# A change to a kernel

A Trainium2 kernel in raw Bass. Each change is traced through the code before it is run; then its result is given, and at the end why.

## The inputs

From the reference program:

~~~python
D_MODEL = 1024
BATCH = 1
SEQ = 256
DEPTH = 1
N_MEM = 256
GRID_W = 64
EPS = 1e-6
ATT_HEADS = 8
ATT_KV_HEADS = 2
ATT_HEAD_DIM = 64
ATT_Q_DIM = ATT_HEADS * ATT_HEAD_DIM
ATT_KV_DIM = ATT_KV_HEADS * ATT_HEAD_DIM
ATT_BLOCK = 128
ROPE_THETA = 10000.0
ROPE_PAIRS_PER_AXIS = ATT_HEAD_DIM // 4
HG_HEADS = 4
HG_HEAD_K = 128
HG_HEAD_V = 128
HG_KEY_DIM = HG_HEADS * HG_HEAD_K
HG_VAL_DIM = HG_HEADS * HG_HEAD_V
HG_CHUNK = 32
MIX_WIDTH = ATT_Q_DIM + HG_VAL_DIM
IN_SPLITS = (ATT_Q_DIM, ATT_KV_DIM, ATT_KV_DIM, HG_KEY_DIM, HG_KEY_DIM, HG_KEY_DIM, HG_VAL_DIM, HG_VAL_DIM)
N_IN = ATT_Q_DIM + 2 * ATT_KV_DIM + 3 * HG_KEY_DIM + 2 * HG_VAL_DIM
X_HEADS = 4
X_HEAD_DIM = D_MODEL // X_HEADS
D_FF = 2816
CONV_W = 3
CHUNK = 64
Q_BLOCK = 128
RMS_EPS = 1e-6
MAX_STREAM_OFFSET_CHUNKS = 512
DA_HEADS = 8
DA_HEAD_DIM = 64
DA_QK_WIDTH = DA_HEADS * 2 * DA_HEAD_DIM
DA_V_DIM = 2 * DA_HEAD_DIM
DA_V_WIDTH = DA_HEADS * DA_V_DIM
MLA_HEADS = 8
MLA_Q_RANK = 384
MLA_KV_RANK = 256
def setup_inputs(seed=0):
    out = dict(first_inputs(seed))
    for name, value in second_inputs(seed + 1).items():
        if name != "x":
            out[name + "_2"] = value
    return out
def setup_inputs(seed=0):
    import zlib
    import numpy as np
    out = dict(_drawn_inputs(seed))
    spreads = {}
    factors = {'q_norm_g': 8.0,
     'k_norm_g': 6.89,
     'conv_b': 3.45,
     'lambda_q1_2': 64.0,
     'lambda_k1_2': 5.265,
     'lambda_q2_2': 36.04,
     'lambda_k2_2': 27.048,
     'da_subln_2': 13.831,
     'q_a_norm_2': 8.0,
     'kv_a_norm_2': 4.694,
     'ln_ffn_post_2': 2.782}
    for name, (base, spread) in spreads.items():
        noise = np.random.default_rng([zlib.crc32(name.encode()), seed]).standard_normal(out[name].shape)
        drawn = base * np.exp(spread * noise) if base else spread * noise
        out[name] = jnp.asarray(drawn.astype(out[name].dtype))
    for name, factor in factors.items():
        out[name] = (out[name] * factor).astype(out[name].dtype)
    return out
~~~

## The kernel

This version passes the check below. Parts that the changes do not touch are left out, as marked.

~~~python
from contextlib import ExitStack
import numpy as np
import concourse.bass as bass
from concourse import mybir
F32 = mybir.dt.float32
F32R = mybir.dt.float32r
I32 = mybir.dt.int32
ALU = mybir.AluOpType
ACT = mybir.ActivationFunctionType
AX = mybir.AxisListType
P = 128
S = 256
D = 1024
KT = D // P
R = S // P
EPS = 1e-6
ATT_HEADS, ATT_KV, ATT_DIM = 8, 2, 64
HG_HEADS, HG_DIM = 4, 128
X_HEADS, X_DIM = 4, 256
FF = 2816
FF_TILES = FF // P
# ... lines 22 to 25 left out
DA_HEADS, DA_DIM = 8, 64
MLA_HEADS, MLA_NOPE, MLA_ROPE = 8, 128, 64
MLA_QK = MLA_NOPE + MLA_ROPE
Q_RANK, KV_RANK = 384, 256
# ... lines 30 to 44 left out
COL_CONVW = 0
COL_CONVB = COL_CONVW + 3 * 2 * FF_TILES
# ... lines 47 to 65 left out
    half = DA_DIM // 2
    t[:, C_INV:C_QROW] = np.float32(1) / np.power(
        np.float32(ROPE_THETA), np.arange(half, dtype=np.float32) * np.float32(2.0 / DA_DIM))
# ... lines 69 to 76 left out
class Banks:
# ... lines 78 to 82 left out
    def take(self, pe, key, bank, readers=1):
# ... lines 84 to 94 left out
    def empty(self, key):
        bank, _, done = self.at[key]
        return self.emptied[bank], done
# ... lines 98 to 101 left out
def build(nc, a, out):
    ctx = ExitStack()
    with ctx:
# ... lines 105 to 113 left out
        B = [sb(f"b{i}", [P, R * D]) for i in range(10)]
        TA, TB = ([sb(n + part, [P, KT * S], F32R) for part in ("hi", "lo")] for n in ("ta", "tb"))
        cst = sb("cst", [P, C_END])
        masks = sb("masks", [P, LEVELS - 1, P])
        COL = sb("col", [P, COL_END])
# ... lines 119 to 136 left out
        def pair(T, at=0, k=KT, n=S):
# ... lines 138 to 140 left out
        hT1, memT, mixT, hTx, oxT, hTf1 = pair(TA), pair(TB), pair(TA), pair(TB), pair(TA), pair(TB)
# ... lines 142 to 146 left out
        NS = HG_HEADS * S
        QD, KD, FD = B[4], B[6], B[5]
        hq, kdiag = B[7][:, 0:NS], B[7][:, NS:2 * NS]
# ... lines 150 to 153 left out
        mem = v3(B[8], 0, R, D)
# ... lines 155 to 162 left out
        cq, ckv = v3(B[4], 0, R, Q_RANK), v3(B[4], R * Q_RANK, R, KV_RANK)
        kr, knT = v3(B[4], R * (Q_RANK + KV_RANK), R, P), v3(B[4], 0, KT, S)
        siga, sigb = v3(B[5], 0, R, D), v3(B[6], 0, R, D)
        merged = siga
# ... lines 167 to 184 left out
        banks = Banks([sem(f"filled{i}") for i in range(8)], [sem(f"emptied{i}") for i in range(8)])
# ... lines 186 to 238 left out
        def gain_at(name):
            return COL_GAIN + KT * GAINS.index(name)
        named = {}
        def s(name):
            if name not in named:
                named[name] = sem(name)
            return named[name]
# ... lines 246 to 291 left out
        def piece(name, src, k0=0):
# ... lines 293 to 353 left out
        def _(pe):
# ... lines 355 to 366 left out
            def turned_tiles(name):
                for m in range(4):
                    operand(2 * m, f"{name}.{m}")
            def tile_there(k):
                for key in waits_at.pop(k, ()):
                    pe.wait_ge(*banks.empty(key))
# ... lines 373 to 387 left out
            def gemm_rows(name, T, part=None, readers=1):
                _, _, k, n = chunks[index[name]]
                count = len(pieces_of[name])
                lo, end = {None: (0, count), 0: (0, count // 2), 1: (count // 2, count)}[part]
# ... lines 392 to 407 left out
            def cols_half(name, T, half, readers=1):
                key = f"{name}.{half}"
                for j in range(2):
# ... lines 411 to 414 left out
                    for i in range(KT):
                        tile_there(i)
                        mm = products(o, [t[:, i, :] for t in w], [t[:, i, :] for t in T], i == 0, i == KT - 1)
# ... lines 418 to 420 left out
            def turn(key, src, tiles, b, readers):
                banks.take(pe, key, b, readers)
                for j, k in enumerate(tiles):
                    for r in range(R):
                        mm = pe.transpose(bank[b][:, j * S + r * P:j * S + (r + 1) * P],
                                          src[:, r, k * P:(k + 1) * P], ident)
                mm.then_inc(banks.fill(key), 1)
            def turn_norm(name):
                pe.wait_ge(s(f"{name}_rows"), 2)
                for m in range(4):
                    turn(f"{name}.{m}", rows, [2 * m, 2 * m + 1], M[m], 2)
# ... lines 432 to 437 left out
            turn_norm("pre_mix_g")
            turned_tiles("pre_mix_g")
            for half in range(2):
# ... lines 441 to 451 stand in the diff
                return bass.AP(base.tensor, base.offset, [list(base.ap[0])] + dims)
            def level(n):
                pe.wait_ge(s("scan_dve"), SCAN_DVE[n])
# ... lines 455 to 457 left out
                for b in range(2):
                    key = f"level{n}.{b}"
                    banks.take(pe, key, M[b])
                    for j in range(4):
# ... lines 462 to 464 left out
                        if n == 0:
                            l, rhs = kdiag[:, at:at + P], hq[:, at:at + P]
                        elif n < LEVELS:
                            h = 1 << (n - 1)
                            l, rhs = kdiag[:, at:at + P], halves(QD, h, head, r)
                        else:
                            other = head * S + (1 - r) * P
                            l = KD[:, r * NS + at:r * NS + at + P]
                            rhs = QD[:, (1 - r) * NS + other:(1 - r) * NS + other + P]
# ... lines 474 to 487 left out
            after_level(2, (gemm_rows, "aq", hT1, 0))
            after_level(3, (gemm_rows, "aq", hT1, 1))
# ... lines 490 to 495 stand in the diff
                pe.wait_ge(*banks.empty(f"level8.{b}"))
            for r in range(R):
                pe.wait_ge(*banks.empty(f"hi.{r}"))
# ... lines 499 to 509 left out
            def attend(name, units, ready, scores, values, spans, fill=(), v_every=1, pv=None):
                turned = [u for u in range(units) if (u + 1) % v_every == 0]
                for step in range(units + 2):
# ... lines 513 to 534 left out
                    if step >= 2 and step - 2 in turned:
                        u = step - 2
                        n = turned.index(u)
                        pe.wait_ge(*banks.empty(f"{name}.t{u}"))
# ... lines 539 to 555 left out
            def ready1():
                for k in ("q1T.0", "q1T.1", "k1T", "akv.0", "akv.1"):
                    pe.wait_ge(*banks.empty(k))
            def scores1(h, o, r, n):
                lo = (h % 2) * ATT_DIM
# ... lines 561 to 585 left out
            def readyx():
                for c in range(2):
                    for half in range(2):
                        pe.wait_ge(*banks.empty(f"w_xq{c}.{half}"))
                        pe.wait_ge(*banks.empty(f"xkv{c}.{half}"))
                        pe.wait_ge(*banks.empty(f"xkv{2 + c}.{half}"))
# ... lines 592 to 663 left out
            for r in range(R):
                pe.wait_ge(*banks.empty(f"cq.{r}"))
                pe.wait_ge(*banks.empty(f"ckvr.{r}"))
# ... lines 667 to 683 left out
            def ready_da():
                for n in ("qaT", "kaT"):
                    for m in range(4):
                        pe.wait_ge(*banks.empty(f"{n}.{m}"))
                for n in ("va0", "va1"):
                    for r in range(R):
                        pe.wait_ge(*banks.empty(f"{n}.{r}"))
            def scores_da(u, o, r, n):
                h, lo = u // 2, (u % 2) * DA_DIM
                pe.matmul(o, qaT[lo:lo + DA_DIM, h, r * P:(r + 1) * P], kaT[lo:lo + DA_DIM, h, 0:n],
# ... lines 694 to 702 left out
            fill_da = []
            for n in ("ga0", "ga1", "gb0", "gb1"):
                for r in range(R):
                    fill_da.append((gemm_rows, (n, hT2, r)))
# ... lines 707 to 712 stand in the diff
                    o = bank[banks.at[key][0]][:, j * S:(j + 1) * S]
                    for i in range(Q_RANK // P):
                        mm = products(o, [t[:, i, j] for t in w], [t[:, i, :] for t in cqT],
# ... lines 716 to 718 left out
            def uq_ready():
                for k in ("cqT.0", "cqT.1", "ckvT"):
                    pe.wait_ge(*banks.empty(k))
# ... lines 722 to 736 left out
            def ukv_k(i):
                m, w = next_piece("ukv")
                for b in range(2):
                    key = f"ukv.{2 * i + b}"
                    banks.take(pe, key, next_g())
                    for j in range(2):
                        o = bank[banks.at[key][0]][:, j * S:(j + 1) * S]
                        for k in range(2):
                            mm = products(o, [t[:, k, 2 * b + j] for t in w], [t[:, k, :] for t in ckvT],
                                          k == 0, k == 1)
                    mm.then_inc(banks.fill(key), 1)
                piece_used(m, mm, key)
            def ukv_v(c):
                m, w = next_piece("ukv")
                for r in range(R):
                    key = f"ukv.v{c}{r}"
                    banks.take(pe, key, next_g())
                    for k in range(2):
                        mm = products(bank[banks.at[key][0]][:, :], [t[:, k, r * P:(r + 1) * P] for t in ckvT],
# ... lines 756 to 770 stand in the diff
            for m in range(2):
                turn(f"qrT.{m}", qr, [2 * m, 2 * m + 1], M[m], 1)
            def ready_mla():
                for k in [f"qrT.{m}" for m in range(2)] + ["krT"] + [f"ukv.{i}" for i in range(4)] + \
                        [f"ukv.v{c}{r}" for c in range(2) for r in range(R)] + \
                        [f"uq{c}.{i}" for c in range(2) for i in range(2)]:
                    pe.wait_ge(*banks.empty(k))
            def scores_mla(h, o, r, n):
                lo = (h % 2) * MLA_ROPE
                pe.matmul(o, qnT[:, h, r * P:(r + 1) * P], knT[:, h, 0:n], start=True, stop=False)
                pe.matmul(o, qrT[lo:lo + MLA_ROPE, h // 2, r * P:(r + 1) * P],
                               krT[lo:lo + MLA_ROPE, 0:n], start=False, stop=False)
# ... lines 783 to 790 left out
            def oa_ready():
                for m in range(4):
                    pe.wait_ge(*banks.empty(f"oaT.{m}"))
            attend("mla", MLA_HEADS, ready_mla, scores_mla, values_mla, (P, S),
                   fill=[(turn_oa, ()), (oa_ready, ())] +
                        [(gemm_rows, (f"w_proj_a_2{c}", oaT, r)) for c in range(2) for r in range(R)])
            for h in range(MLA_HEADS):
# ... lines 798 to 805 stand in the diff
                gemm_rows(f"w_o_2{c}", mergedT)
            ffn(2, hTf2, "ln_ffn_pre_2")
        @block.sync
        def _(sp):
            def load(name):
                _, w, k, n = chunks[index[name]]
                before = slot_before[name]
# ... lines 813 to 815 left out
                elif before is not None:
                    sp.wait_ge(*lo_done(pieces_of[before][-1]))
                sp.dma_start(weights(name), w.rearrange("(k p) n -> p k n", p=P)
                             ).then_inc(weights_in[slot_of[name]], 16)
            def load_ffn(f, gate, val, down, between):
                def up(i):
                    for j, (n, w) in enumerate((("gate", gate), ("val", val))):
# ... lines 823 to 832 left out
                before = chunks[:FFN1_AT] if f == 1 else chunks
# ... lines 834 to 843 left out
            def row_gain(name, before=None):
                if before is not None:
                    sp.wait_ge(s(before), 4)
# ... lines 847 to 856 left out
            for t, lo, src in COL_PARTS[0::2]:
                sp.dma_start(stage_col[t][lo:lo + src.shape[0], :], src).then_inc(s("col_in"), 16)
            load_all(names[:SLOTS])
            sp.dma_start(mem, a["mem"].rearrange("(r p) n -> p r n", p=P)).then_inc(s("mem_in"), 16)
# ... lines 861 to 875 left out
        def _(pool):
# ... lines 877 to 881 left out
            def rstd(name, waits, ms, dim, r_out):
                for w in waits:
# ... lines 884 to 909 left out
            pool.wait_ge(s("k_ready"), 4)
            pool.tensor_tensor(kdiag, KD[:, 0:NS], KD[:, NS:2 * NS], ALU.add).then_inc(s("scan_pool"), 1)
            for half in range(2):
                pool.wait_ge(*banks.empty(f"hq.{half}"))
            pool.tensor_tensor(QD[:, 0:NS], hq, FD[:, NS:2 * NS], ALU.mult).then_inc(s("scan_pool"), 1)
# ... lines 915 to 942 left out
            rstd("cq", [(s("cq_sq"), 2)], stats["cq"][0], Q_RANK, stats["cq"][1])
            rstd("ckv", [(s("ckv_sq"), 2)], stats["ckv"][0], KV_RANK, stats["ckv"][1])
            for n, name in enumerate(ROPE2_ORDER):
                if name == ("qr", 0, 0):
                    for chunk_name in ("ga0", "ga1", "gb0", "gb1"):
                        split_lo(chunk_name)
                    split_lo("uq0")
# ... lines 950 to 957 left out
                pool.wait_ge(*banks.empty(rope2_key(name)))
                pool.tensor_tensor(o[:, :, 0], o[:, :, 0], t[:, :, 1], ALU.add).then_inc(s("rope2"), 1)
                pool.tensor_tensor(o[:, :, 1], o[:, :, 1], t[:, :, 0], ALU.add).then_inc(s("rope2"), 1)
                if name[0] == "kr":
                    r = name[2]
                    pool.wait_ge(s("rope2"), 2 * (n + 1))
                    pool.tensor_copy(kr[:, r, 64:128], kr[:, r, 0:64]).then_inc(s("kr_rows"), 1)
# ... lines 965 to 977 stand in the diff
        @block.scalar
        def _(act):
            act.dma_start(cst[:, :], a["tables"]).then_inc(s("const_in"), 16)
            for t, lo, src in COL_PARTS[1::2]:
                act.dma_start(stage_col[t][lo:lo + src.shape[0], :], src).then_inc(s("col_in"), 16)
            hi_at = [0]
            def ahead(upto):
                while hi_at[0] < min(upto, len(pieces)):
                    m = hi_at[0]
                    hi_at[0] += 1
                    name, src, _ = pieces[m]
                    act.wait_ge(weights_in[slot_of[name]], 16 * slot_use[name])
                    if m >= PIECES:
                        act.wait_ge(*pair_free(m, FFN1_PIECE, s("ffn1_halves")))
# ... lines 992 to 1002 stand in the diff
                                       accum_out=stats[name][0][:, r:r + 1]).then_inc(s(f"{name}_sq"), 1)
                    else:
                        for c in range(2):
                            act.wait_ge(s(added), 2 * r + c + 1)
                            q = slice(c * 512, (c + 1) * 512)
# ... lines 1008 to 1020 stand in the diff
                    for j in range(2):
                        k = 2 * m + j
# ... lines 1023 to 1028 stand in the diff
                    "p (j n) -> p j n", n=S), ACT.Copy, scale=scale).then_inc(banks.release(key), 1)
            pre_norm("pre_mix_g", x, [(s("x_in"), 16)], hT1, gain_at("pre_mix_g"),
                     lambda: ahead_of("hff", 3))
# ... lines 1032 to 1041 left out
            def apply(key, dst, func):
                act.wait_ge(*banks.full(key))
                act.activation(dst, bank[banks.at[key][0]][:, 0:512], func).then_inc(banks.release(key), 1)
            for half in range(2):
                ahead_of("hff", 5 + 2 * half)
                apply(f"hff.{half}", FD[:, half * 512:(half + 1) * 512], ACT.Sigmoid)
# ... lines 1048 to 1066 stand in the diff
                               scale=1.0 if scale is None else scale).then_inc(banks.release(key), 1)
            def gather_keys(n):
                h = 1 << (n - 1)
                act.wait_ge(s("k_ready"), 4)
                act.wait_ge(s("scan_dve"), SCAN_DVE[n])
# ... lines 1072 to 1074 left out
                for d in range(2):
                    dst = kdiag.rearrange("p (b two h) -> p b two h", two=2, h=h)[:, :, d, :]
                    act.activation(dst, side(KD, d, h, d), ACT.Copy).then_inc(s("scan_keys"), 1)
# ... lines 1078 to 1091 left out
            for r in range(R):
                act.wait_ge(*banks.empty(f"aq.{r}"))
                act.wait_ge(*banks.empty(f"akv.{r}"))
# ... lines 1095 to 1110 left out
            def square_oa(h):
                act.wait_ge(*banks.empty(f"da.o{2 * h + 1}"))
# ... lines 1113 to 1116 left out
            def attend(name, units, spans, fill=(), v_every=1, limit=len(pieces)):
                turned = [u for u in range(units) if (u + 1) % v_every == 0]
                for step in range(units + 1):
                    if step < units:
                        u = step
                        act.wait_ge(s(f"{name}_max"), (1 if spans[0] == S else R) * (u + 1))
                        if u >= 4:
                            before = u - 4 if u - 4 in turned else u - 3
                            act.wait_ge(*banks.full(f"{name}.t{before}"))
                        key = f"{name}.s{u}"
                        b = M[u % 2]
                        for r in range(R):
                            act.activation(probs[:, u % 4, r * S:r * S + spans[r]],
                                           bank[b][:, r * S:r * S + spans[r]], ACT.Exp,
                                           bias=smax[name][:, R * u + r:R * u + r + 1],
# ... lines 1132 to 1185 left out
            def down_hi(f, i, k):
                last = isinstance(i, int) and i == FF_ITERS - 1
                if k == 0:
                    act.wait_ge(s(f"ffn{f}_last_down_in"), 16) if last else act.wait_ge(
# ... lines 1190 to 1197 stand in the diff
                    gate(i, g)
                    if not first:
                        down_hi(f, i - 1, 0)
                        down_hi(f, i - 1, 1)
                    down_hi(f, i, 0) if end else up_hi(f, i + 1, 0)
                    if first:
                        up_hi(f, i + 1, 1)
                    val(i, g)
                    if not first:
                        down_hi(f, i, 1) if end else up_hi(f, i + 1, 1)
                    if not end:
                        up_hi(f, i + 1, 2)
                    silu(i, g)
                    if not end:
                        up_hi(f, i + 1, 3)
                up_hi(f, 0, 3)
                body(0, 0, first=True)
# ... lines 1215 to 1218 left out
                body(FF_ITERS - 1, 0, end=True)
            for m in range(2):
                hi_of(f"recT.{m}", mixT, 2 + m)
# ... lines 1222 to 1228 stand in the diff
                    ahead_of(f"w_xq{c}", 5 + 2 * half)
                    take_rows(f"w_xq{c}.{half}", B[2][:, lo:lo + 512], scale=X_DIM ** -0.5)
# ... lines 1231 to 1238 stand in the diff
                    act.wait_ge(s("ffn1_prod"), i - 1)
                for c in range(2):
                    at = j * FF_TILES + c
                    act.activation(conv[g][:, 2 * j + c, :], bank[G[2 * g + j]][:, c * S:(c + 1) * S],
                                   ACT.Identity,
                                   bias=COL[:, bass.ds(i * 2 + (COL_CONVB + at), 1)],
                                   scale=COL[:, bass.ds(i * 2 + (COL_CONVW + 2 * FF_TILES + at), 1)]
                                   ).then_inc(s("ffn1_mid"), 1)
            def conv_silu(i, g):
                act.wait_ge(s("ffn1_gate"), i * 2 + 2)
                act.activation(ffe[g], conv[g][:, 0:2, :].rearrange("p a b -> p (a b)"), ACT.Silu
                               ).then_inc(s("ffn1_silu"), 1)
# ... lines 1251 to 1257 stand in the diff
                for r in range(R):
                    key = f"{name}.{r}" if name == "cq" else f"ckvr.{r}"
                    act.wait_ge(*banks.full(key))
                    at = (0 if name == "cq" else R * Q_RANK) + r * n
# ... lines 1262 to 1276 left out
            fill_da = [(lambda: None, ())]
            for n, dst in (("ga", siga), ("gb", sigb)):
                for c in range(2):
                    for r in range(R):
                        fill_da.append((take_rows, (f"{n}{c}.{r}", dst[:, r, c * 512:(c + 1) * 512])))
            for c in range(2):
                for i in range(2):
                    lo = (2 * c + i) * 512
                    fill_da.append((take_rows, (f"uq{c}.{i}", B[2][:, lo:lo + 512], 512, MLA_QK ** -0.5)))
                fill_da += [(lambda: None, ())] * 2
            attend("da", 2 * DA_HEADS, (P, S), fill=fill_da, v_every=2)
            square_oa(DA_HEADS - 1)
            for c in range(2):
                for r in range(R):
                    act.wait_ge(*banks.empty(f"ga{c}.{r}"))
                    act.wait_ge(*banks.empty(f"gb{c}.{r}"))
            for gate in (siga, sigb):
# ... lines 1294 to 1304 left out
            ahead_of("w_o_20", 3)
            for m in range(4):
                hi_of(f"mergedT.{m}", mergedT, m)
# ... lines 1308 to 1314 stand in the diff
                    act.wait_ge(s("ffn2_prod"), i - 1)
                act.activation(ffe[g], bank[G[2 * g]][:, :], ACT.Silu).then_inc(s("ffn2_silu"), 1)
# ... lines 1317 to 1319 left out
        def _(dve):
# ... lines 1321 to 1343 left out
            def ahead_of(name, n):
                ahead(pieces_of[name][0] + n)
            def pre_norm(name, src, T, gain, before, between):
                before()
# ... lines 1348 to 1356 stand in the diff
                    o = bank[M[m]]
                    for j in range(2):
                        k = 2 * m + j
                        i = dve.scalar_tensor_tensor(T[1][:, k, :], o[:, j * S:(j + 1) * S],
# ... lines 1361 to 1366 stand in the diff
                high, low = (part[:, 2 * m:2 * m + 2, :] for part in T)
                if gain is None:
                    i = dve.tensor_tensor(low, o, high.bitcast(F32), ALU.subtract)
                else:
                    i = dve.scalar_tensor_tensor(low, o, gain, high.bitcast(F32), ALU.mult, ALU.subtract)
# ... lines 1372 to 1375 left out
            dve.wait_ge(*banks.empty("cols"))
# ... lines 1377 to 1383 left out
            pre_norm("pre_mix_g", x, hT1, gain_at("pre_mix_g"), lambda: None, lambda: ahead_of("hff", 3))
# ... lines 1385 to 1401 left out
            step(dve.tensor_tensor(ang[:, 1], ang[:, 1], ang[:, 2], ALU.add))
# ... lines 1403 to 1408 left out
            dve.tensor_reduce(lam_dot, lamv[:, 0:4:2, :], AX.X, ALU.add).then_inc(s("lam_dots"), 1)
            ahead_of("hfb", 3)
            dve.wait_ge(s("lb_exp"), 1)
            step(dve.tensor_tensor(lb_max.rearrange(two, d=2), e[:, :, 0], e[:, :, 1], ALU.add))
            step(dve.reciprocal(lb_max, lb_max))
            step(dve.tensor_tensor(lb.rearrange(two, d=2), e[:, :, 0], lb_max.rearrange(two, d=2), ALU.mult))
            step(dve.tensor_scalar(lb_left, lb, -1.0, 1.0, ALU.mult, ALU.add))
            def forget(name, d):
                for half in range(2):
                    t = FD[:, d * NS + half * 512:d * NS + (half + 1) * 512]
                    dve.wait_ge(*banks.empty(f"h{name}.{half}"))
                    for j in range(2):
                        c = 4 * d + 2 * half + j
                        f = dve.tensor_scalar(t[:, j * S:(j + 1) * S], t[:, j * S:(j + 1) * S],
                                              lb_left[:, c:c + 1], lb[:, c:c + 1], ALU.mult, ALU.add)
                    f.then_inc(s(f"{name}_ready"), 1)
            ahead_of("hfb", 4)
# ... lines 1426 to 1437 stand in the diff
                    src = psum(key).rearrange("p (b n) -> p b n", n=P)
                    if n == 0 or n == LEVELS:
                        dst = (Adiag if n == 0 else Aoff)[:, 4 * b:4 * b + 4, :]
                        dve.tensor_copy(dst, src).then_inc(banks.release(key), 1)
                    else:
                        dve.wait_ge(*banks.empty(f"level{n - 1}.{b}"))
                        dve.copy_predicated(Adiag[:, 4 * b:4 * b + 4, :],
                                            masks[:, n - 1:n, :].bitcast(I32).to_broadcast([P, 4, P]),
                                            src).then_inc(banks.release(key), 1)
            def double(n):
# ... lines 1448 to 1450 left out
                dve.wait_ge(s("scan_dve"), 1 + 3 * n)
                if n == 0:
                    dve.wait_ge(s("k_ready"), 4)
                    dve.wait_ge(s("scan_pool"), 1)
                tot = totals(0, n)
                dve.tensor_tensor(side(QD, 1, h, 1), side(QD, 1, h, 1), spread(tot, 0, h),
                                  ALU.mult).then_inc(s("scan_dve"), 1)
                dve.tensor_tensor(side(KD, 0, h, 0), side(KD, 0, h, 0), spread(tot, 1, h),
                                  ALU.mult).then_inc(s("scan_dve"), 1)
                two = tot.rearrange("p (n two) -> p n two", two=2)
                dve.tensor_tensor(totals(0, n + 1), two[:, :, 0], two[:, :, 1], ALU.mult).then_inc(s("scan_dve"), 1)
# ... lines 1462 to 1475 left out
            for r in range(R):
                dve.wait_ge(s("qk1_squares"), r + 1)
                dve.tensor_reduce(stats["qk1"][0][:, r * 10:(r + 1) * 10],
                                  rtmp[:, r * 640:(r + 1) * 640].rearrange("p (h d) -> p h d", d=64),
                                  AX.X, ALU.add).then_inc(s("qk1_sq"), 1)
# ... lines 1481 to 1512 left out
            for r in range(R):
                dve.wait_ge(*banks.empty(f"hg.{r}"))
# ... lines 1515 to 1517 left out
            for r in range(R):
                dve.wait_ge(s("rec_squares"), r + 1)
                dve.tensor_reduce(stats["rec"][0][:, r * 4:(r + 1) * 4],
                                  recsq[:, r, :].rearrange("p (h d) -> p h d", d=P), AX.X,
                                  ALU.add).then_inc(s("rec_sq"), 1)
# ... lines 1523 to 1525 left out
            def finish_rec():
                dve.wait_ge(s("rec_rstd"), 1)
                for r in range(R):
                    dve.wait_ge(*banks.empty(f"rec.{r}"))
# ... lines 1530 to 1532 left out
            def attend(name, units, spans, take, fill=(), v_every=1):
                turned = [u for u in range(units) if (u + 1) % v_every == 0]
                for n in range(units + 2):
                    if 1 <= n <= units:
                        u = n - 1
                        dve.wait_ge(*banks.empty(f"{name}.s{u}"))
# ... lines 1539 to 1545 left out
                        elif u % 2 == 1:
                            first = [probs[:, (u - 1) % 4, r * S:r * S + spans[r]] for r in range(R)]
# ... lines 1548 to 1576 left out
            def take_att1(h, o):
                lo = (h % 2) * ATT_DIM
# ... lines 1579 to 1583 left out
            def residual(name, keys, loads):
# ... lines 1585 to 1591 left out
                for r in range(R):
                    for c in range(2):
                        dve.wait_ge(*banks.empty(keys[2 * c + r]))
                        q = slice(c * 512, (c + 1) * 512)
                        dve.scalar_tensor_tensor(x[:, r, q], rows[:, r, q], stats[name][1][:, r:r + 1], x[:, r, q],
                                                 ALU.mult, ALU.add).then_inc(s(f"{name}_added"), 1)
# ... lines 1598 to 1620 left out
            def first_halves(f, first, end):
                for q in range(first, end):
                    up_lo(f, 0, q)
            def ffn_out(f, i, g, val, waits):
                for w in waits:
# ... lines 1626 to 1660 left out
            def conv_taps(i, g, j):
                done_sem = s(("ffn1_gate", "ffn1_conv")[j])
                for last in range(2):
                    for c in range(2):
# ... lines 1665 to 1667 left out
                        if last == 0:
                            dve.wait_ge(s("ffn1_mid"), i * 4 + 2 * j + 2)
                            dst, src = conv[g][:, t, 1:S], u[:, 0:S - 1]
                            tap_sem = s("ffn1_tap")
                        else:
                            dve.wait_ge(s("ffn1_tap"), i * 4 + t + 1)
                            dst, src = conv[g][:, t, 0:S - 1], u[:, 1:S]
                            tap_sem = done_sem
                        dve.scalar_tensor_tensor(dst, src, w, dst, ALU.mult, ALU.add).then_inc(tap_sem, 1)
# ... lines 1677 to 1681 left out
            pre_norm("ln_mix_pre_2", x, hT2, gain_at("ln_mix_pre_2"),
                     lambda: ahead_of("cq", 2), lambda: ahead_of("cq", 3))
# ... lines 1684 to 1689 left out
            step(dve.tensor_scalar(lam, lam, -LAMBDA_INIT, None, ALU.add))
# ... lines 1691 to 1704 left out
                if item[0] != "kr":
                    i.then_inc(banks.release(rope2_key(item)), 1)
                rotated[0] += 1
# ... lines 1708 to 1713 stand in the diff
                    if name == "ckv":
                        dve.wait_ge(s("ckv_sq"), r + 1)
                        rotate(z[:, n:n + MLA_ROPE])
# ... lines 1717 to 1719 left out
            ahead_of("qa0", 3)
            for n, then in (("qa0", "qa1"), ("qa1", "ka0"), ("ka0", "ka1")):
# ... lines 1722 to 1724 left out
            def take_gained(key, T, tiles, gain):
                o = psum(key, S * len(tiles))
                for j, k in enumerate(tiles):
                    mark(dve.tensor_scalar(T[0][:, k, :], o[:, j * S:(j + 1) * S], COL[:, gain + k:gain + k + 1],
                                           None, ALU.mult))
                own()
                for j, k in enumerate(tiles):
                    i = dve.scalar_tensor_tensor(T[1][:, k, :], o[:, j * S:(j + 1) * S],
                                                 COL[:, gain + k:gain + k + 1], T[0][:, k, :].bitcast(F32),
# ... lines 1734 to 1746 left out
            fill_da = [(lambda: None, ())] * 10
# ... lines 1748 to 1763 left out
            attend("da", 2 * DA_HEADS, (P, S), take_da, fill=fill_da, v_every=2)
# ... lines 1765 to 1771 left out
            def gated_a(c, r):
                q = slice(c * 512, (c + 1) * 512)
                key = f"w_proj_a_2{c}.{r}"
                dve.wait_ge(s("gates"), 2)
                dve.tensor_tensor(merged[:, r, q], psum(key), siga[:, r, q], ALU.mult
# ... lines 1777 to 1780 left out
            def take_mla(h, o):
                return split_out(*(t[:, h, :] for t in obT), o[:, 0:S])
# ... lines 1783 to 1797 stand in the diff
            residual("w_o_2", quarters("w_o_2"), 4)
            pre_norm("ln_ffn_pre_2", x, hTf2, gain_at("ln_ffn_pre_2"),
                     lambda: first_halves(2, 0, 2), lambda: first_halves(2, 2, 3))
# ... lines 1801 to 1805 left out
INPUTS = [
    "x", "mem", "pre_mix_g", "w_in", "q_norm_g", "k_norm_g", "hg_lb", "hg_out_norm_g", "w_out", "pre_x_g",
    "post_mix_g", "mem_norm_g", "w_xq", "w_xkv", "w_xo", "post_x_g", "pre_ffn_g", "w_up", "conv_w", "conv_b",
    "w_down", "post_ffn_g", "positions_2", "ln_mix_pre_2", "w_in_2", "lambda_q1_2", "lambda_k1_2",
    "lambda_q2_2", "lambda_k2_2", "da_subln_2", "q_a_norm_2", "w_uq_2", "kv_a_norm_2", "w_ukv_2",
    "w_proj_a_2", "w_proj_b_2", "w_o_2", "ln_mix_post_2", "ln_ffn_pre_2", "w_ffn_gate_2", "w_ffn_up_2",
# ... lines 1812 to 1828 left out
~~~

## The check

Each version is built for the chip and then run in the instruction-level simulator with its race detector on. The run must end, and the outputs must be finite and agree with the reference within bounds. A version can fail by a data race, a semaphore race, a deadlock, NaN or inf, wrong values, a read of memory that it has not written, or a refusal by the build. The simulator fills memory that was never written with NaN and refuses most reads of bytes that still belong to an earlier tile.

## Change 1, to the kernel above

~~~diff
--- before.py
+++ after.py
@@ -441,11 +441,9 @@
                 cols_half("hff", hT1, half)
             for half in range(2):
                 cols_half("hfb", hT1, half)
-            turn_norm("mem_norm_g")
             for half in range(2):
                 cols_half("hq", hT1, half)
-            for m in range(4):
-                pe.wait_ge(*banks.empty(f"mem_norm_g.{m}"))
+            turn_norm("mem_norm_g")
             def halves(T, h, head, r):
                 base = T[:, head * S + r * P:head * S + (r + 1) * P]
                 dims = [[2 * h, P // (2 * h)], [NS + h, 2]] + ([[1, h]] if h > 1 else [])
@@ -490,6 +488,7 @@
             after_level(4, (gemm_rows, "akv", hT1))
             after_level(5, (gemm_rows, "hg", hT1, 0))
             after_level(6, (gemm_rows, "hg", hT1, 1))
+            turned_tiles("mem_norm_g")
             after_level(7, (cols_half, "xkv0", memT, 0), (cols_half, "xkv0", memT, 1))
             after_level(8, (turn_qk1,))
             for b in range(2):
@@ -707,6 +706,8 @@
             def uq_nope(c, half):
                 name = f"uq{c}"
                 key = f"{name}.{half}"
+                if key == "uq0.0":
+                    uq_ready()
                 m, w = next_piece(name)
                 banks.take(pe, key, next_g())
                 for j in range(2):
@@ -756,15 +757,14 @@
                                       [t[:, k].rearrange("p h d -> p (h d)") for t in w], k == 0, k == 1)
                     mm.then_inc(banks.fill(key), 1)
                 piece_used(m, mm, key)
-            fill_da += [(uq_ready, ())]
             for c in range(2):
                 for i in range(2):
                     fill_da.append((uq_nope, (c, i)))
                 for i in range(2):
                     fill_da.append((uq_rope, (c, i)))
+            for i in range(2):
+                fill_da.append((ukv_k, (i,)))
             attend("da", 2 * DA_HEADS, ready_da, scores_da, values_da, (P, S), fill=fill_da, v_every=2)
-            for i in range(2):
-                ukv_k(i)
             for i in range(2):
                 ukv_v(i)
             pe.wait_ge(s("rope2"), ROPE2["qr"])
@@ -798,8 +798,10 @@
                 operand(h, f"mla.o{h}")
             for c in range(2):
                 gemm_rows(f"w_proj_b_2{c}", obT)
-            pe.wait_ge(s("merged"), 4)
             for m in range(4):
+                pe.wait_ge(s("merged"), 2 if m < 2 else 3)
+                if m >= 2:
+                    pe.wait_ge(s("merged_last"), 1)
                 turn(f"mergedT.{m}", merged, [2 * m, 2 * m + 1], M[m], 2)
             turned_tiles("mergedT")
             for c in range(2):
@@ -965,13 +967,11 @@
             rstd_oa(1)
             for name in ("w_proj_a_20", "w_proj_a_21"):
                 split_lo(name)
-            for c in range(2):
-                for r in range(R):
-                    n = 2 * c + r
-                    pool.wait_ge(*banks.empty(f"w_proj_a_2{c}.{r}"))
-                    pool.wait_ge(*banks.empty(f"w_proj_b_2{c}.{r}"))
-                    m = merged[:, r, c * 512:(c + 1) * 512]
-                    pool.tensor_tensor(m, m, sigb[:, r, c * 512:(c + 1) * 512], ALU.add).then_inc(s("merged"), 1)
+            for c, r in ((0, 0), (0, 1), (1, 0)):
+                pool.wait_ge(*banks.empty(f"w_proj_a_2{c}.{r}"))
+                pool.wait_ge(*banks.empty(f"w_proj_b_2{c}.{r}"))
+                m = merged[:, r, c * 512:(c + 1) * 512]
+                pool.tensor_tensor(m, m, sigb[:, r, c * 512:(c + 1) * 512], ALU.add).then_inc(s("merged"), 1)
             rstd_post("w_o_2")
             rstd_post("ln_ffn_pre_2")
             rstd_post("ffn2")
@@ -992,11 +992,11 @@
                     act.activation(piece_pair(m)[0], src, ACT.Copy).then_inc(s("hi_done"), 1)
             def ahead_of(name, n):
                 ahead(pieces_of[name][0] + n)
-            def pre_norm(name, src, waits, T, gain, between, added=None):
+            def pre_norm(name, src, waits, T, gain, between, added=None, before=None):
                 for w in waits:
                     act.wait_ge(*w)
                 if added:
-                    between()
+                    before()
                 for r in range(R):
                     if not added:
                         act.activation(rows[:, r, :], src[:, r, :], ACT.Square,
@@ -1008,13 +1008,15 @@
                             act.activation(rows[:, r, q], src[:, r, q], ACT.Square,
                                            accum_out=stats[name][0][:, 2 * c + r:2 * c + r + 1]
                                            ).then_inc(s(f"{name}_sq"), 1)
+                if added:
+                    between()
                 act.wait_ge(s(f"{name}_rstd"), 1)
                 act.activation(rows[:, 0, :], src[:, 0, :], ACT.Copy,
                                scale=stats[name][1][:, 0:1]).then_inc(s(f"{name}_rows"), 1)
-                if not added:
-                    between()
                 if name == "pre_mix_g":
                     act.wait_ge(*banks.empty("cols"))
+                elif not added:
+                    between()
                 for m in range(4):
                     key = f"{name}.{m}"
                     act.wait_ge(*banks.full(key))
@@ -1023,6 +1025,8 @@
                         i = act.activation(T[0][:, k, :], bank[M[m]][:, j * S:(j + 1) * S], ACT.Copy,
                                            scale=COL[:, gain + k:gain + k + 1])
                     i.then_inc(banks.release(key), 1)
+                if name == "pre_mix_g":
+                    between()
             def hi_of(key, T, m, scale=1.0):
                 act.wait_ge(*banks.full(key))
                 act.activation(T[0][:, 2 * m:2 * m + 2, :], bank[banks.at[key][0]][:, :].rearrange(
@@ -1048,19 +1052,19 @@
             for half in range(2):
                 ahead_of("hfb", 5 + 2 * half)
                 apply(f"hfb.{half}", FD[:, NS + half * 512:NS + (half + 1) * 512], ACT.Sigmoid)
+            def scan_inputs():
+                for d, n in enumerate(("ff", "fb")):
+                    act.wait_ge(s(f"{n}_ready"), 2)
+                    for half in range(2):
+                        lo = d * NS + half * 512
+                        act.activation(KD[:, lo:lo + 512], FD[:, lo:lo + 512], ACT.Identity,
+                                       bias=1.0, scale=-1.0).then_inc(s("k_ready"), 1)
+                ahead_of("hq", 5)
+                apply("hq.0", hq[:, 0:512], ACT.Silu)
+                ahead_of("hq", 6)
+                apply("hq.1", hq[:, 512:1024], ACT.Silu)
             pre_norm("mem_norm_g", mem, [(s("mem_in"), 16)] + [banks.full(f"pre_mix_g.{m}") for m in range(4)],
-                     memT, gain_at("mem_norm_g"), lambda: None)
-            ahead_of("hq", 5)
-            for d, n in enumerate(("ff", "fb")):
-                act.wait_ge(s(f"{n}_ready"), 2)
-                for half in range(2):
-                    lo = d * NS + half * 512
-                    act.activation(KD[:, lo:lo + 512], FD[:, lo:lo + 512], ACT.Identity,
-                                   bias=1.0, scale=-1.0).then_inc(s("k_ready"), 1)
-            for half in range(2):
-                apply(f"hq.{half}", hq[:, half * 512:(half + 1) * 512], ACT.Silu)
-                if half == 0:
-                    ahead_of("hq", 6)
+                     memT, gain_at("mem_norm_g"), scan_inputs)
             def take_rows(key, dst, n=512, scale=None):
                 act.wait_ge(*banks.full(key))
                 act.activation(dst, bank[banks.at[key][0]][:, 0:n], ACT.Copy,
@@ -1190,8 +1194,8 @@
                         s(f"ffn{f}_down_in"), 16 * i + 16)
                 n = down_half(i, k)
                 ffn_half(f, n, n if isinstance(n, int) else 8 + k, "last_down" if last else "down", k)
-            def first_halves(f):
-                for q in range(3):
+            def first_halves(f, first, end):
+                for q in range(first, end):
                     up_hi(f, 0, q)
             def ffn(f, gate, val, silu):
                 def body(i, g, first=False, end=False):
@@ -1222,7 +1226,7 @@
             ahead_of("w_out1", 3)
             post_rows("w_out")
             pre_norm("pre_x_g", x, [], hTx, gain_at("pre_x_g"), lambda: ahead_of("w_xq0", 3),
-                     added="w_out_added")
+                     added="w_out_added", before=lambda: ahead_of("w_xq0", 2))
             for c in range(2):
                 for half in range(2):
                     lo = (2 * c + half) * 512
@@ -1231,8 +1235,8 @@
             attend("attx", X_HEADS, (S, S))
             ahead_of("w_xo1", 3)
             post_rows("w_xo")
-            pre_norm("pre_ffn_g", x, [], hTf1, gain_at("pre_ffn_g"), lambda: first_halves(1),
-                     added="w_xo_added")
+            pre_norm("pre_ffn_g", x, [], hTf1, gain_at("pre_ffn_g"), lambda: first_halves(1, 2, 3),
+                     added="w_xo_added", before=lambda: first_halves(1, 0, 2))
             def conv_middle(i, g, j):
                 act.wait_ge(s("ffn1_halves"), up_half(i, 2 * j + 1) + 1)
                 if j == 0 and not (isinstance(i, int) and i < 2):
@@ -1251,7 +1255,8 @@
             ffn(1, lambda i, g: conv_middle(i, g, 0), lambda i, g: conv_middle(i, g, 1), conv_silu)
             post("ffn1", [f"ffn1.{m}" for m in range(4)])
             pre_norm("ln_mix_pre_2", x, [], hT2, gain_at("ln_mix_pre_2"),
-                     lambda: ahead_of("cq", 3), added="ffn1_added")
+                     lambda: ahead_of("cq", 3), added="ffn1_added",
+                     before=lambda: ahead_of("cq", 2))
             ahead_of("ckvr", 3)
             for name, n in (("cq", Q_RANK), ("ckv", KV_RANK)):
                 ahead_of("ckvr" if name == "cq" else "qa0", 3)
@@ -1308,7 +1313,8 @@
             ahead_of("w_o_21", 3)
             post_rows("w_o_2")
             pre_norm("ln_ffn_pre_2", x, [], hTf2, gain_at("ln_ffn_pre_2"),
-                     lambda: first_halves(2), added="w_o_2_added")
+                     lambda: first_halves(2, 2, 3), added="w_o_2_added",
+                     before=lambda: first_halves(2, 0, 2))
             def gate_silu(i, g):
                 act.wait_ge(s("ffn2_halves"), up_half(i, 1) + 1)
                 if not (isinstance(i, int) and i < 2):
@@ -1348,9 +1354,10 @@
                 dve.wait_ge(s(f"{name}_rstd"), 1)
                 dve.tensor_scalar(rows[:, 1, :], src[:, 1, :], stats[name][1][:, 1:2], None,
                                   ALU.mult).then_inc(s(f"{name}_rows"), 1)
-                between()
                 if name == "pre_mix_g":
                     dve.wait_ge(*banks.empty("cols"))
+                else:
+                    between()
                 for m in range(4):
                     key = f"{name}.{m}"
                     dve.wait_ge(*banks.empty_but_last(key))
@@ -1361,6 +1368,8 @@
                                                      COL[:, gain + k:gain + k + 1], T[0][:, k, :].bitcast(F32),
                                                      ALU.mult, ALU.subtract)
                     i.then_inc(banks.release(key), 1)
+                if name == "pre_mix_g":
+                    between()
             def lo_of(key, T, m, gain=None):
                 dve.wait_ge(*banks.empty_but_last(key))
                 o = bank[banks.at[key][0]][:, :].rearrange("p (j n) -> p j n", n=S)
@@ -1426,12 +1435,12 @@
             forget("ff", 0)
             ahead_of("hq", 3)
             forget("fb", 1)
-            pre_norm("mem_norm_g", mem, memT, gain_at("mem_norm_g"), lambda: None, lambda: None)
-            ahead_of("hq", 5)
-            ahead_of("hq", 6)
-            for half in range(2):
-                dve.wait_ge(*banks.empty(f"hq.{half}"))
-            dve.tensor_tensor(QD[:, NS:2 * NS], hq, FD[:, 0:NS], ALU.mult).then_inc(s("scan_dve"), 1)
+            def scan_inputs():
+                ahead_of("hq", 6)
+                for half in range(2):
+                    dve.wait_ge(*banks.empty(f"hq.{half}"))
+                dve.tensor_tensor(QD[:, NS:2 * NS], hq, FD[:, 0:NS], ALU.mult).then_inc(s("scan_dve"), 1)
+            pre_norm("mem_norm_g", mem, memT, gain_at("mem_norm_g"), lambda: None, scan_inputs)
             def keep_level(n):
                 for b in range(2):
                     key = f"level{n}.{b}"
@@ -1708,6 +1717,8 @@
             def rotate_bank(key, units):
                 rotate(psum(key, units * 64))
             for name, dst, n in (("cq", cq, Q_RANK), ("ckv", ckv, KV_RANK)):
+                if name == "ckv":
+                    ahead_of("qa0", 3)
                 for r in range(R):
                     key = f"{'cq' if name == 'cq' else 'ckvr'}.{r}"
                     z = psum(key, n + (MLA_ROPE if name == "ckv" else 0))
@@ -1783,15 +1794,19 @@
             own()
             attend("mla", MLA_HEADS, (P, S), take_mla,
                    fill=[(oaT_lo, ())] + [(lambda: None, ())] * 2 + [(gated_a, (c, r)) for c in range(2) for r in range(R)])
-            ahead_of("w_proj_b_21", 4)
-            ahead_of("w_o_20", 3)
             for c in range(2):
+                ahead_of("w_proj_b_21", 3 + c)
+                if c:
+                    ahead_of("w_o_20", 3)
                 for r in range(R):
                     q = slice(c * 512, (c + 1) * 512)
                     key = f"w_proj_b_2{c}.{r}"
                     dve.wait_ge(s("gates"), 4)
                     dve.tensor_tensor(sigb[:, r, q], psum(key), sigb[:, r, q], ALU.mult
                                       ).then_inc(banks.release(key), 1)
+            dve.wait_ge(*banks.empty(key))
+            dve.wait_ge(*banks.empty("w_proj_a_21.1"))
+            dve.tensor_tensor(merged[:, 1, q], merged[:, 1, q], sigb[:, 1, q], ALU.add).then_inc(s("merged_last"), 1)
             for m in range(4):
                 lo_of(f"mergedT.{m}", mergedT, m)
             ahead_of("w_o_21", 4)
~~~

### Trace

1. Hunks in order.
   - PE: `turn_norm("mem_norm_g")` moves behind the `hq` columns. Its four empty waits go, and `turned_tiles("mem_norm_g")` appears before level 7. Banks M[0..3], `rows`, `memT`.
   - PE: `uq_ready` moves from a fill item into `uq_nope` at `uq0.0`. `ukv_k` becomes two fill items of `attend("da")`. G banks and weight pieces.
   - PE: `mergedT` turns wait on `merged` >= 2 or 3, plus the new `merged_last`.
   - Pool: three merged adds instead of four.
   - ACT: `pre_norm` gains `before`, and `between` moves. `scan_inputs` now runs inside the mem norm. `first_halves` takes a range. Callers pass split counts.
   - DVE: `between` moves for `pre_mix_g`. `scan_inputs` runs inside the mem norm. `ahead_of("qa0", 3)` comes before `ckv`. The `w_proj_b` splits are spread out, and DVE makes the fourth merged add.

2. Does moving the mem turn make a cycle? PE now runs hff, hfb, hq, then `pe.wait_ge(s("mem_norm_g_rows"), 2)`. ACT gives one increment after the row 0 copy and DVE one after row 1, and both come before `between()`. ACT then enters `scan_inputs`, which waits for `ff_ready`/`fb_ready` at 2. DVE's `forget` calls stand before its `pre_norm`, so those arrive. ACT's `apply("hq.0")` needs PE's hq columns, which no longer stand behind the mem turn. No cycle here.

3. Do the hq splits feed PE? ACT's earlier `ahead_of("hfb", 7)` appears to reach hq piece 2, counting four pieces per name (two halves of two). DVE's `ahead_of("hq", 3)` then makes the low parts 0..2, enough for hq.0 (pieces 0, 1). ACT's `ahead_of("hq", 5)` provides high 3 before it waits on hq.0. DVE's `ahead_of("hq", 6)` makes low 3 first, so hq.1 can run. High 5 comes after hq.0, and nothing ahead of it waits on low 5. DVE then waits for the two hq empties, which ACT's two `apply` calls give. Only after that do ACT and DVE wait on the mem banks. Closed.

4. Is M[0] safe for level 0? The build order of takes on M is still pre_mix, mem, level0. `banks.take(pe, key, M[b])` is the point at which a bank changes owner. Its body is left out, but it is the same call that already hands M[b] from level n-1 to level n. Level 0 reads hq behind `scan_dve`; DVE increments that only after both hq empties. PE reaches level 0 after the turns, while DVE keeps level 0 after finishing mem, so each finds its partner.

5. Who orders `memT` before xkv0? `turned_tiles` registers tiles 0, 2, 4, 6 with the keys `mem_norm_g.0..3`. `cols_half` calls `tile_there(i)`, which waits `banks.empty(key)`. The registration stands after the hg rows and before `after_level(7, ...)`, so the hT1 products do not pop it. The thresholds on M[0] and M[1] are older than the level counts and are already met; those on M[2] and M[3] wait for both readers. Closed by `pe.wait_ge(*banks.empty(key))`.

6. Is `rows` overwritten too early? ACT's squares still wait for `banks.full("pre_mix_g.m")`, so PE has finished the first transposes. Later users come after ACT and DVE have waited for the mem turns to fill. Nothing in the move advances a write to `rows`.

7. `pre_mix_g`: both engines now run `ahead_of("hff", 3)` after the T writes. PE's turns need no weight piece, only rows. ACT writes highs after releasing its part, and DVE waits on those highs after its own part. No loop.

8. The `added` norms: ACT runs `before()` (two splits), the squares, `between()` (the third), then the rstd wait. `name_added` comes from DVE's `residual`, which precedes DVE's own `pre_norm`. Pool's rstd needs only the squares. If DVE's `before` wanted all three highs, ACT would still reach the third, because the squares' waits lie behind DVE. `first_halves` covers q = 0, 1 then 2, so the order of `up_hi` and the count of halves are unchanged; `ffn` still adds q = 3 before its first `body`.

9. DVE `ahead_of("qa0", 3)` before ckv: ACT makes the same call at the start of its own ckv turn, after cq rows whose fills do not depend on DVE's ckv. Low parts go in order, so PE's ckvr pieces are split before qa0's and can be used to free their pairs. The later call becomes a no-op.

10. Fill positions. The old PE list is 8 + 1 + 8 = 17 items; the new one is 8 + 8 + 2 = 18, against `units + 2` = 18 steps. The `uq_ready` waits sit at index 8 in both. `uq0.0` moves to index 8 while ACT's take sits at index 9, so PE leads by one. Piece order and next_g order are kept: `ukv_k` still follows `uq_rope` and precedes `ukv_v`.

11. Can `ukv_k` block inside the attention? Assuming four G banks, ukv.0..3 reuse the banks of uq1.0, uq1.1 and the last two rope results. ACT empties uq1.0 and uq1.1 at its indices 14 and 15 (1 + 8 + 4 + 1 = 14). The rope banks are emptied by DVE's fill, whose tail is left out. A deadlock would need DVE to rotate the last one only after `da.o15`, with PE issuing that value product after its fill. The placement of fill within a step is left out on all three engines. ACT's supply of high ukv pieces inside `attend` (it has a `limit` on pieces) is also left out. `square_oa(7)` waits on `da.o15`, so those highs must come earlier. This stays open, with no printed line showing a cycle.

12. `knT` aliases `cq`, `ckv` and `kr` in B[4]. The turns of cq, ckv and kr are not among the lines after `attend`, whereas `qrT` is. `uq_ready` includes cqT and ckvT and now precedes `uq0.0`, hence ukv. The krT turn itself is left out. The evacuators still wait on the ukv fill. No printed conflict.

13. Merged. Turns m = 0, 1 read columns 0..511, from Pool's adds (0,0) and (0,1), with `merged` >= 2. Turns m = 2, 3 read columns 512..1023, from (1,0) with `merged` >= 3 and (1,1) with `merged_last` >= 1. In the DVE add, `key` is `w_proj_b_21.1` and `q` is 512:1024 after the loop. The wait on that empty covers the same-engine write of sigb, which the Trainium skill's VectorE page says needs a semaphore. The wait on `w_proj_a_21.1` covers `gated_a`. Both inputs start at partition 0 in SBUF, which is legal. Pool's and DVE's adds touch disjoint slices.

14. The spread splits: `ahead_of("w_proj_b_21", 3)` before c = 0, then 4 and `w_o_20` at 3. The c = 0 product needs only `w_proj_b_20`. Piece 3 of 21 is split before DVE waits for c = 1's results. The highs of `w_o_20` need pairs freed by PE, whose banks `gated_a` has released. Closed.

15. Weighing: no certain fault shows. The riskiest change is `ukv_k` at fill indices 16 and 17, where a hang is possible but rests on lines left out. The riskiest new access in printed code is DVE's last merged add, closed by `dve.wait_ge(*banks.empty(key))` and `merged_last`. The forecast is a pass, with deadlock as the main alternative.

Verdict before the run: it passes the check (chance of passing: 69 in 100).

### Result

The version passed the check.

## Why change 1 passed

A near version failed with a semaphore race:

~~~text
SemaphoreRace: DVE (I-8296) increments semaphore 145:merged from 3 to 4 and is not ordered after PE (I-3982)'s wait for it >= 2, which can be met by Pool (I-5304) (incremented it to 1), Pool (I-5307) (incremented it to 2) and also by Pool (I-5304) (incremented it to 1) and this update: on hardware the wait may pass after either.
~~~

From that version to this one:

~~~diff
--- before.py
+++ after.py
@@ -800,5 +800,7 @@
                 gemm_rows(f"w_proj_b_2{c}", obT)
             for m in range(4):
-                pe.wait_ge(s("merged"), 2 if m < 2 else 4)
+                pe.wait_ge(s("merged"), 2 if m < 2 else 3)
+                if m >= 2:
+                    pe.wait_ge(s("merged_last"), 1)
                 turn(f"mergedT.{m}", merged, [2 * m, 2 * m + 1], M[m], 2)
             turned_tiles("mergedT")
@@ -1805,5 +1807,5 @@
             dve.wait_ge(*banks.empty(key))
             dve.wait_ge(*banks.empty("w_proj_a_21.1"))
-            dve.tensor_tensor(merged[:, 1, q], merged[:, 1, q], sigb[:, 1, q], ALU.add).then_inc(s("merged"), 1)
+            dve.tensor_tensor(merged[:, 1, q], merged[:, 1, q], sigb[:, 1, q], ALU.add).then_inc(s("merged_last"), 1)
             for m in range(4):
                 lo_of(f"mergedT.{m}", mergedT, m)
~~~

The easiest place to break is the split of the four merged adds between two engines. Pool makes three, in the order `((0, 0), (0, 1), (1, 0))`, each incrementing `merged`. DVE makes the fourth. Its waits, on the empties of `w_proj_b_21.1` and `w_proj_a_21.1`, are met by DVE's own releases, so they say nothing about Pool's progress.

In the near version DVE also incremented `merged`. The message names PE (I-3982) waiting for 2: it can be met by Pool (I-5304) and Pool (I-5307), or by Pool (I-5304) and DVE (I-8296). In the second case the add for `(0, 1)` need not be done, while `turn("mergedT.0", ...)` reads columns 0 to 255 of both rows.

Here DVE uses `.then_inc(s("merged_last"), 1)`. `merged` then has one source, so 2 means the first two Pool adds and 3 means all three. `pe.wait_ge(s("merged_last"), 1)` covers the fourth add before m = 2 and 3.

The rule behind the message: an increment that a counting wait does not count, and that could stand in for one it counts, must be ordered after that wait or after the increments that the wait counts. That one Pool add's increment follows the previous one's fits the code and the passing run.

On a chip. No chip run of this version is shown, and a pass in the simulator leaves that open.

The trace in hindsight. The forecast was right. Step 13 decided it by matching each turn's columns to the adds and to both semaphores. It did not ask whether another mix of increments could meet `merged` >= 2, which the second semaphore rules out here.

Step 11 is false in "ACT empties uq1.0 and uq1.1 at its indices 14 and 15 (1 + 8 + 4 + 1 = 14)": one empty item, eight gate items, then two takes and two empty items for `uq0` put `uq1.0` at 13 and `uq1.1` at 14.

Steps 3, 4, 11, 12 and 14 rested partly on left-out lines or a guess, such as four pieces per name or four G banks. The run completed, which settles step 11's open hang and step 12's aliasing doubt for this simulated build only.

To carry over. When part of a counted sequence moves to a second engine, check for each wait threshold whether an increment from the new engine could stand in for one the wait meant; here a separate semaphore for that engine kept each count to one meaning.
